# A change to a kernel

A Trainium2 kernel in raw Bass for eight cores. Each change is traced through the code before it is run; then its result is given, and at the end why.

## The inputs

From the reference program:

~~~python
D_MODEL = 1024
BATCH = 1
SEQ = 1024
DEPTH = 1
CHUNK = 64
D_MIX = D_MODEL
HG_WIDTH = D_MIX // 2
DA_WIDTH = D_MIX - HG_WIDTH
HG_HEADS = 4
HG_DK = HG_WIDTH // HG_HEADS
HG_DV = HG_DK
DA_HEADS = 4
DA_DV = DA_WIDTH // DA_HEADS
DA_DH = DA_DV // 2
Q_BLOCK = 128
HG_Q_COLS = HG_HEADS * HG_DK
HG_F_COLS = HG_HEADS * HG_DK
HG_I_COLS = HG_HEADS * HG_DV
HG_G_COLS = HG_HEADS * HG_DV
DA_Q_COLS = DA_HEADS * 2 * DA_DH
DA_K_COLS = DA_HEADS * 2 * DA_DH
DA_V_COLS = DA_HEADS * DA_DV
D_IN = HG_Q_COLS + HG_F_COLS + HG_I_COLS + HG_G_COLS + DA_Q_COLS + DA_K_COLS + DA_V_COLS
D_CAT = HG_HEADS * HG_DV + DA_HEADS * DA_DV
PEER_HEADS = 8
PEER_N_KEYS = 128
PEER_N_EXPERTS = PEER_N_KEYS * PEER_N_KEYS
PEER_D_KEY = 256
PEER_HALF = PEER_D_KEY // 2
PEER_TOPK = 16
TOKEN_BLOCK = 128
RMS_EPS = 1e-6
kernel_name = "hymba_hgrn2_diffattn_peer_block"
_drawn_inputs = setup_inputs
def setup_inputs(seed: int = 0) -> dict:
    key = jax.random.key(seed)
    ks = jax.random.split(key, 16)
    f32 = jnp.float32
    nrm = lambda k, shape, s: jax.random.normal(k, shape, f32) * s
    gain = lambda k, shape: 1.0 + 0.02 * jax.random.normal(k, shape, f32)
    return {
        "x": nrm(ks[0], (BATCH, SEQ, D_MODEL), 1.0),
        "norm_mix_w": gain(ks[1], (DEPTH, D_MODEL)),
        "w_in": nrm(ks[2], (DEPTH, D_MODEL, D_IN), D_MODEL ** -0.5),
        "hgrn_lb_param": nrm(ks[3], (DEPTH + 1, HG_HEADS * HG_DK), 0.5),
        "hgrn_norm_w": gain(ks[4], (DEPTH, HG_DV)),
        "diff_lambda": nrm(ks[5], (DEPTH, 4, DA_DH), 0.1),
        "diff_norm_w": gain(ks[6], (DEPTH, DA_DV)),
        "w_out": nrm(ks[7], (DEPTH, D_CAT, D_MODEL), D_CAT ** -0.5),
        "norm_ffn_w": gain(ks[8], (DEPTH, D_MODEL)),
        "peer_w_query": nrm(ks[9], (DEPTH, D_MODEL, PEER_HEADS * PEER_D_KEY), D_MODEL ** -0.5),
        "peer_sub_keys": nrm(ks[10], (DEPTH, PEER_HEADS, 2, PEER_N_KEYS, PEER_HALF), PEER_HALF ** -0.5),
        "peer_u": nrm(ks[11], (DEPTH, PEER_N_EXPERTS, D_MODEL), D_MODEL ** -0.5),
        "peer_v": nrm(ks[12], (DEPTH, PEER_N_EXPERTS, D_MODEL), 0.5),
        "norm_final_w": gain(ks[13], (D_MODEL,)),
    }
def setup_inputs(seed=0):
    import zlib
    import numpy as np
    out = dict(_drawn_inputs(seed))
    spreads = {}
    factors = {}
    for name, (base, spread) in spreads.items():
        noise = np.random.default_rng([zlib.crc32(name.encode()), seed]).standard_normal(out[name].shape)
        drawn = base * np.exp(spread * noise) if base else spread * noise
        out[name] = __import__('jax').numpy.asarray(drawn.astype(out[name].dtype))
    for name, factor in factors.items():
        out[name] = (out[name] * factor).astype(out[name].dtype)
    return out
~~~

## The kernel

This version passes the check below. Parts that the changes do not touch are left out, as marked.

~~~python
from contextlib import ExitStack
import concourse.bass as bass
import numpy as np
from concourse import mybir
F32 = mybir.dt.float32
F32R = mybir.dt.float32r
U32 = mybir.dt.uint32
ALU = mybir.AluOpType
ACT = mybir.ActivationFunctionType
AX_X = mybir.AxisListType.X
CORES = 8
P = 128
T = 1024
D = 1024
KD = D // P
TT = T // P
HEADS = 4
# ... lines 18 to 21 left out
KEYS = 128
# ... lines 23 to 26 left out
RING = 8
# ... lines 28 to 30 left out
Q_, F_, I_, G_, DQ_, DK_, DV_ = range(7)
ORDER = (F_, Q_, I_, DQ_, DK_, G_, DV_)
GROUPS = [(s, g) for s in ORDER for g in (range(8) if s in (F_, I_, DK_, DV_) else range(1))]
GROUP = {sg: n for n, sg in enumerate(GROUPS)}
# ... lines 35 to 37 left out
def feature_tile(s, g):
    return (g % HEADS, g // HEADS) if s == F_ else (g // 2, g % 2)
def half(i):
    return slice(512 * i, 512 * (i + 1))
def group_bank(n):
    return F_BANKS[n] if n < 8 else (n - 6) % 3
def evacuator(n):
    return "dve" if GROUPS[n][0] in (F_, DK_) else "act"
def evacuated(n):
    return evacuator(n), sum(evacuator(m) == evacuator(n) for m in range(n + 1))
def spread(ap, axis, n):
    ap = ap.unsqueeze(axis)
    shape = list(ap.shape)
    shape[axis] = n
    return ap.broadcast_to(shape)
class Links:
    def __init__(self, eng, sem):
        self.eng, self.sem, self.n = eng, sem, 0
    def __call__(self, ins):
        self.n += 1
        ins.then_inc(self.sem, 1)
        self.eng.wait_ge(self.sem, self.n)
def build(nc, x_t, x_n, w_in, w_out, w_q, sub_t, uv, norm_mix, norm_ffn, norm_ffn_t, norm_fin, lb, hg_norm, da_norm, lam, cst,
          level_masks, key_mask, out):
    with ExitStack() as ctx:
        base = (nc.sbuf_base + 127) // 128 * 128
        def at(name, kb, shape, dt=F32):
            return nc.alloc_sbuf_tensor_at(name, shape, dt, offset=base + int(kb * 1024))
        def sem(name):
            return ctx.enter_context(nc.semaphore(name))
        PS = ctx.enter_context(nc.psum_tensor("PS", [P, 8, 512], F32))
        def bank(b):
            return PS[:, b, :]
        def flat(b, n=2):
            return PS[:, b:b + n, :].rearrange("p a b -> p (a b)")
        def tiles(b, n=1):
            return PS[:, b:b + n, :].rearrange("p a (b c) -> p (a b) c", c=P)
# ... lines 75 to 78 left out
        mix_w = at("mix_w", 3.25, [P, KD])
        lb_in = at("lb_in", 3.3125, [P, 2, HEADS])
# ... lines 81 to 88 left out
        h_ss, h_r, y_bias, y_r = (small[:, 56 + i:57 + i] for i in range(4))
        y_ss = small[:, 60:62]
        l_sum, l_rec, mx, nmx = (small[:, 64 + 8 * i:72 + 8 * i].rearrange("p (h c) -> p h c", c=2) for i in range(4))
        g_nmax, g_sum, g_rec = (small[:, 96 + 8 * i:104 + 8 * i] for i in range(3))
# ... lines 93 to 99 stand in the diff
        SQ = at("SQ", 172, [P, KD, T])
        SSQ = at("SSQ", 164, [P, T])
        F, DK = at("F", 128, [P, HEADS, T]), at("DK", 128, [P, HEADS, T])
        INP, DV = at("INP", 144, [P, TT, 512]), at("DV", 144, [P, TT, 512])
        QRAW = at("QRAW", 204.5, [P, 512])
        Q, DQ, GATE = (at(n, 160 + 2 * i, [P, HEADS, P]) for i, n in enumerate(("Q", "DQ", "GATE")))
        LOGF, KOWN, STATE = (at(n, 166 + 2 * i, [P, HEADS, P]) for i, n in enumerate(("LOGF", "KOWN", "STATE")))
# ... lines 107 to 109 left out
        M = [at(f"M{i}", 199 + 4 * i, [P, 8, P]) for i in range(2)]
        PROD = [at(f"PROD{i}", 181 + 4 * i, [P, T - P]) for i in range(2)]
        KT = at("KT", 190, [P, TT - 1, 512])
        HGJ = at("HGJ", 172, [P, 512])
# ... lines 114 to 133 stand in the diff
        GEXP = at("GEXP", 164.5, [P, SLOTS])
        SU = [at(f"SU{i}", 188 + i, [P, 2, KEYS]) for i in range(2)]
        SU2 = at("SU2", 190, [P, 2, KEYS])
        CAND, CAND2 = at("CAND", 191, [P, TOPK * TOPK]), at("CAND2", 192, [P, TOPK * TOPK])
        EQ, EQ2 = at("EQ", 193, [P, 2, TOPK, TOPK]), at("EQ2", 195, [P, 2, TOPK, TOPK])
        TOPV, TOPI = at("TOPV", 197, [P, 2, TOPK]), at("TOPI", 197.25, [P, 2, TOPK], U32)
        TOPC, TOPP = at("TOPC", 197.5, [P, SLOTS]), at("TOPP", 198, [P, TOPK], U32)
# ... lines 141 to 154 stand in the diff
            sem(n) for n in ("xh", "xl", "sq_done", "ssq_done", "w_hi", "w_used"))
        w_lo = {"pool": sem("w_lo_pool"), "dve": sem("w_lo_dve")}
        rstd_out, q_raw, q_tr, q_own = (sem(n) for n in ("rstd_out", "q_raw", "q_tr", "q_own"))
        set_up, sum_done, root_done, rstd_ready, proj_done = (
            sem(n) for n in ("set_up", "sum_done", "root_done", "rstd_ready", "proj_done"))
        out_of = {"act": sem("evac_act"), "dve": sem("evac_dve")}
        lb_shift, lb_exp = sem("lb_shift"), sem("lb_exp")
        f_sig, f_ready, log_done, kt_ready, kt_tr, kt_out, state_done, state_out = (
            sem(n) for n in ("f_sig", "f_ready", "log_done", "kt_ready", "kt_tr", "kt_out", "state_done", "state_out"))
        hg_diff, hg_exp, hg_q, hg_k, hg_scores, hg_mask, hg_o, hg_root, hg_ready, gate_ready = (
            sem("hg_" + n) for n in ("diff", "exp", "q", "k", "scores", "mask", "o", "root", "ready", "gate"))
        at_s, at_max, at_exp, at_comb, at_tr, at_t, at_o, da_root, da_ready = (
            sem(n) for n in ("at_s", "at_max", "at_exp", "at_comb", "at_tr", "at_t", "at_o", "da_root", "da_ready"))
        wo_hi, wo_lo = sem("wo_hi"), [sem(f"wo_lo{part}") for part in range(2)]
        mt_tr, mt_hi, mt_lo, wo_done, h_ready, h_root, h_tr, hw_out, h_norm = (
            sem(n) for n in ("mt_tr", "mt_hi", "mt_lo", "wo_done", "h_ready", "h_root", "h_tr", "hw_out", "h_norm"))
        q_done, q_out, sc_done, sc_out, su_used, idx_ready, top_ready, g_exp, g_ready = (
            sem(n) for n in ("q_done", "q_out", "sc_done", "sc_out", "su_used", "idx_ready", "top_ready", "g_exp", "g_ready"))
        dot, diag, fma, y_half, y_sq, y_bias_ready, y_root, y_norm = (
            sem(n) for n in ("dot", "diag", "fma", "y_half", "y_sq", "y_bias_ready", "y_root", "y_norm"))
        y_ready = [sem(f"y_ready{i}") for i in range(2)]
        zeros_ready, warm, last_ready, v_last_in = (sem(n) for n in ("zeros_ready", "warm", "last_ready", "v_last_in"))
        act_own, dve_own = sem("act_own"), sem("dve_own")
# ... lines 178 to 191 left out
        def wait_all(eng, waits):
            for semaphore, count in waits:
                eng.wait_ge(semaphore, count)
        def w_free(c):
            before, k = c // KD - 1, c % KD
            if k == KD - 1:
                return proj_done, sum(GROUPS[n][0] in ORDER[:before + 1] for n in range(len(GROUPS)))
            return w_used, before * (KD - 1) + k + 1
        @block.sync
# ... lines 201 to 207 stand in the diff
                sp.dma_start(XRAW[:, k, half(0)], x_t[:, k, half(0)]).then_inc(x_in[k], 16)
            for k in range(KD):
                sp.dma_start(XRAW[:, k, half(1)], x_t[:, k, half(1)]).then_inc(x2_in[k], 16)
            for dst, src in ((consts[:, :], cst), (lb_in[:, :, :], lb), (lam_in[:, :, :], lam), (hg_gain[:, :], hg_norm),
                             (da_gain[:, :], da_norm), (ffn_col[:, :], norm_ffn_t)):
                sp.dma_start(dst, src).then_inc(consts_in, 16)
            for dst, src in ((masks[:, :, :], level_masks), (kmask[:, :], key_mask)):
                sp.dma_start(dst, src).then_inc(masks_in, 16)
# ... lines 216 to 252 stand in the diff
                    if group_bank(m) == group_bank(n):
                        who, count = evacuated(m)
                        pe.wait_ge(out_of[who], count)
                        return
            def project(s, g, between=None):
                n, sec = GROUP[s, g], ORDER.index(s) * KD
# ... lines 259 to 270 left out
            def turn_own(n, b):
                pe.wait_ge(q_raw, n + 1)
                for h in range(HEADS):
                    mm = pe.transpose(tiles(b)[:, h, :], QRAW[:, h * P:(h + 1) * P], ident)
                mm.then_inc(q_tr, 1)
            pe.wait_ge(zeros_ready, 1)
            for _ in range(WARM_UP):
# ... lines 278 to 284 stand in the diff
                    elif j == 1:
                        pe.wait_ge(xl, k + 1)
# ... lines 287 to 293 stand in the diff
            def token_norms():
                pe.wait_ge(rstd_ready, 1)
                for t in range(TT):
                    mm = pe.matmul(tiles(6, 2)[:, t, :], rstd_col[:, 2 * t:2 * t + 1].broadcast_to([P, P]), ident,
                                   start=True, stop=True)
                mm.then_inc(sum_done, 1)
            for k in range(KD):
                pe.wait_ge(xl, KD + k + 1)
# ... lines 302 to 304 left out
            pe.wait_ge(consts_in, 16 * CONSTS)
# ... lines 306 to 312 left out
            def turn_keys(b):
                if b == 0:
                    pe.wait_ge(kt_ready, HEADS)
                elif b >= 4:
                    pe.wait_ge(kt_out, b - 3)
                for h in range(HEADS):
                    mm = pe.transpose(tiles(4 + b % 4)[:, h, :], F[:, h, (b + 1) * P:(b + 2) * P], ident)
# ... lines 320 to 331 left out
            who, count = evacuated(GROUP[I_, 7])
            pe.wait_ge(out_of[who], count)
            pe.wait_ge(kt_out, TT - 1)
            for h in range(HEADS):
                hs = slice(h * P, (h + 1) * P)
                for b in range(TT - 1):
                    mm = pe.matmul(tiles(3)[:, h, :], KT[:, b, hs], INP[:, b + 1, hs], start=b == 0, stop=b == TT - 2)
            mm.then_inc(state_done, 1)
            def hg_score(h):
# ... lines 341 to 344 left out
                if h >= 2:
                    pe.wait_ge(hg_mask, h - 1)
                for l in range(8):
                    k, q = (KL[p][:, l, :], QL[p][:, l + 1, :]) if l < LEVELS else (KOWN[:, h, :], Q[:, h, :])
                    mm = pe.matmul(tiles(4 + 2 * p, 2)[:, l, :], k, q, start=True, stop=True)
                mm.then_inc(hg_scores, 1)
            def hg_output(h):
                p, hs = h % 2, slice(h * P, (h + 1) * P)
                pe.wait_ge(hg_mask, h + 1)
                pe.wait_ge(state_out, 1)
                pe.matmul(tiles(3)[:, h, :], QL[p][:, 1, :], INP[:, 0, hs], start=True, stop=False)
                pe.matmul(tiles(3)[:, h, :], QL[p][:, 0, :], STATE[:, h, :], start=False, stop=True).then_inc(hg_o, 1)
            project(DK_, 0)
            turn_own(1, 7)
            hg_score(0)
            project(DK_, 1)
            pe.wait_ge(q_own, 2)
            hg_score(1)
            project(DK_, 2)
            hg_output(0)
            project(DK_, 3)
            hg_output(1)
            hg_score(2)
            project(DK_, 4)
            hg_score(3)
            project(DK_, 5)
            hg_output(2)
            project(DK_, 6)
            hg_output(3)
            project(DK_, 7)
            project(G_, 0)
            def att_scores(h):
                if h == 0:
                    who, count = evacuated(GROUP[DK_, 7])
                    pe.wait_ge(out_of[who], count)
                else:
                    pe.wait_ge(at_max, 2 * h)
                for i in range(2):
                    for c in range(2):
                        cs = slice(64 * c, 64 * c + 64)
                        mm = pe.matmul(bank(4 + 2 * c + i), DQ[cs, h, :], DK[cs, h, half(i)], start=True, stop=True)
                        if i == 1:
                            mm.then_inc(at_s, 1)
            def att_turn(h):
                pe.wait_ge(at_comb, h + 1)
                if h == 0:
                    pe.wait_ge(at_max, 2 * HEADS)
                elif h >= 2:
                    pe.wait_ge(at_t, h - 1)
                for j in range(TT):
                    mm = pe.transpose(tiles(4 + 2 * (h % 2), 2)[:, j, :], P0[h][:, j * P:(j + 1) * P], ident)
                mm.then_inc(at_tr, 1)
# ... lines 397 to 404 left out
            for h in range(HEADS):
                mm = pe.transpose(tiles(4)[:, h, :], HG[:, h * P:(h + 1) * P], ident)
            mm.then_inc(mt_tr, 1)
            who, count = evacuated(GROUP[DV_, 7])
            pe.wait_ge(out_of[who], count)
            for h in range(HEADS):
                pe.wait_ge(at_t, h + 1)
                for j in range(TT):
                    mm = pe.matmul(tiles(3)[:, h, :], AT[h][:, j, :], DV[:, j, h * P:(h + 1) * P], start=j == 0,
                                   stop=j == TT - 1)
            mm.then_inc(at_o, 1)
            def project_out(part):
                pe.wait_ge(mt_hi, part + 1)
                for i in range(2):
                    pe.wait_ge(wo_hi, 2 * part + i + 1)
                    pe.wait_ge(wo_lo[part], i + 1)
# ... lines 421 to 427 stand in the diff
                        mm = pe.matmul(bank(i), MTL[:, k, :], WOH[part][:, j, half(i)], start=False, stop=k == KD - 1)
                    if part == 1:
                        mm.then_inc(wo_done, 1)
            project_out(0)
            pe.wait_ge(da_ready, 1)
            for h in range(HEADS):
                mm = pe.transpose(tiles(5)[:, h, :], DA[:, h * P:(h + 1) * P], ident)
            mm.then_inc(mt_tr, 1)
            project_out(1)
            for i in range(2):
                pe.wait_ge(h_ready, i + 1)
                for k in range(4 * i, 4 * i + 4):
                    mm = pe.transpose(tiles(4 + i)[:, k % 4, :], H[:, k * P:(k + 1) * P], ident)
                mm.then_inc(h_tr, 1)
            def queries(h):
                if h % 2 == 0:
                    pe.wait_ge(wq_in[h // 2], 16)
                if h >= 2:
                    pe.wait_ge(q_out, h - 1)
                for a in range(2):
                    ms = slice((h % 2) * 256 + a * P, (h % 2) * 256 + (a + 1) * P)
                    for k in range(KD):
                        if h == 0 and a == 0 and k % 4 == 0:
                            pe.wait_ge(hw_out, k // 4 + 1)
# ... lines 452 to 464 stand in the diff
                    for i in range(2):
                        pe.matmul(bank(2 + i), ident, H[:, half(i)], start=True, stop=False)
                pe.wait_ge(diag, n + 1)
                if n == SLOTS - 1:
                    pe.wait_ge(v_last_in, 16)
                for i in range(2):
                    mm = pe.matmul(bank(2 + i), DIAG[n % 4][:, :], UV[n % RING][:, D + i * 512:D + (i + 1) * 512],
# ... lines 472 to 481 left out
        def _(act):
            link = Links(act, act_own)
            def split(c):
                act.wait_ge(w_raw_in[c % KD], 16 * (c // KD + 1))
                if c >= KD:
                    act.wait_ge(*w_free(c))
                act.copy(WH[:, c % KD, :], WRAW[:, c % KD, :]).then_inc(w_hi, 1)
# ... lines 489 to 491 left out
            def take(s, g):
                n = GROUP[s, g]
                act.wait_ge(proj_done, n + 1)
                dst = {I_: INP[:, g, :], DV_: DV[:, g, :], G_: GATE[:, :, :].rearrange("p h e -> p (h e)"), Q_: QRAW[:, :],
                       DQ_: QRAW[:, :]}[s]
                link(act.activation(dst, bank(group_bank(n)), ACT.Silu if s == G_ else ACT.Copy,
                                    scale=rstd_col[:, 2 * g:2 * g + 1]))
                act.sem_inc(out_of["act"], 1)
                if s in (Q_, DQ_):
                    act.sem_inc(q_raw, 1)
            def take_own(n, dst, b, scale):
                act.wait_ge(q_tr, n + 1)
                act.activation(dst[:, :, :], tiles(b), ACT.Copy, scale=scale).then_inc(q_own, 1)
            act.wait_ge(set_up, 1)
            act.activation(spare[:, 0:1], zero, ACT.Square)
            act.wait_ge(mix_in, 16)
# ... lines 508 to 517 stand in the diff
            act.wait_ge(sum_done, 2)
            act.copy(rstd[:, :], flat(6)).then_inc(rstd_out, 1)
            act.wait_ge(lb_shift, 1)
            act.activation(lb_t, lb_t, ACT.Exp).then_inc(lb_exp, 1)
            act.activation(lam_t, lam_t, ACT.Exp).then_inc(lb_exp, 1)
            def forget(h):
                who, count = evacuated(GROUP[F_, HEADS + h])
                act.wait_ge(out_of[who], count)
# ... lines 526 to 532 left out
            act.wait_ge(f_ready, HEADS)
            act.activation(LOGF[:, :, :], LOGF[:, :, :], ACT.Ln).then_inc(log_done, 1)
            def take_keys(b):
                act.wait_ge(kt_tr, b + 1)
                act.copy(KT[:, b, :], bank(4 + b % 4)).then_inc(kt_out, 1)
# ... lines 538 to 548 left out
            split_section(DK_)
# ... lines 550 to 557 left out
            act.activation(STATE[:, :, :], tiles(3), ACT.Copy, scale=-1.0).then_inc(state_out, 1)
            decay(2)
            decay(3)
            act.wait_ge(hg_o, HEADS)
            for h in range(HEADS):
                ins = act.activation(HGJ[:, h * P:(h + 1) * P], tiles(3)[:, h, :], ACT.Square, accum_out=hg_ss[:, h:h + 1])
            link(ins)
            act.activation(hg_r, hg_ss, ACT.Sqrt, bias=eps, scale=1.0 / P).then_inc(hg_root, 1)
# ... lines 566 to 568 left out
            def probabilities(h):
                for c, dst in enumerate((P0[h], P1[h % 2])):
                    act.wait_ge(at_max, 2 * h + c + 1)
                    act.activation(dst[:, :], dst[:, :], ACT.Exp, bias=nmx[:, h, c:c + 1], scale=0.125,
                                   accum_out=l_sum[:, h, c:c + 1]).then_inc(at_exp, 1)
            def take_turned(h):
                act.wait_ge(at_tr, h + 1)
# ... lines 576 to 587 stand in the diff
            for g in range(4):
                take(DV_, 4 + g)
                take_turned(g)
                if g == 1:
# ... lines 592 to 594 left out
            act.copy(MTH[:, 0:4, :], tiles(4)).then_inc(mt_hi, 1)
            act.wait_ge(at_o, 1)
            for h in range(HEADS):
                ins = act.activation(DAJ[:, h * P:(h + 1) * P], tiles(3)[:, h, :], ACT.Square, accum_out=da_ss[:, h:h + 1])
            link(ins)
            act.activation(da_r, da_ss, ACT.Sqrt, bias=eps, scale=1.0 / P).then_inc(da_root, 1)
            act.wait_ge(mt_tr, 2)
            act.copy(MTH[:, 4:8, :], tiles(5)).then_inc(mt_hi, 1)
            act.wait_ge(h_ready, 2)
            link(act.activation(JUNK[0][:, :], H[:, :], ACT.Square, accum_out=h_ss))
            act.activation(h_r, h_ss, ACT.Sqrt, bias=eps, scale=1.0 / D).then_inc(h_root, 1)
            def queries(h):
# ... lines 607 to 609 left out
                act.copy(QT[h % 2][:, :, :], tiles(4 + h % 2)[:, 0:2, :]).then_inc(q_out, 1)
# ... lines 611 to 615 left out
                act.activation(SU[h % 2][:, :, :], tiles(6 + h % 2)[:, 0:2, :], ACT.Copy, scale=h_r).then_inc(sc_out, 1)
# ... lines 617 to 621 left out
            def slot(n):
# ... lines 623 to 627 left out
                link(act.activation(COEF[:, ns], GELU[:, ns], ACT.Copy, scale=GW[:, ns]))
                if n >= 4:
                    act.wait_ge(fma, n - 3)
                act.activation(DIAG[n % 4][:, :], ident, ACT.Copy, scale=COEF[:, ns]).then_inc(diag, 1)
# ... lines 632 to 635 left out
            act.activation(YJ[:, half(0)], bank(2), ACT.Square, accum_out=y_ss[:, 0:1]).then_inc(y_sq, 1)
            act.wait_ge(fma, SLOTS)
            link(act.activation(YJ[:, half(1)], bank(3), ACT.Square, accum_out=y_ss[:, 1:2]))
            act.wait_ge(y_bias_ready, 1)
            act.activation(y_r, y_ss[:, 1:2], ACT.Sqrt, bias=y_bias, scale=1.0 / D).then_inc(y_root, 1)
            act.wait_ge(y_norm, 1)
            act.activation(Y[:, half(0)], Y[:, half(0)], ACT.Copy, scale=y_r).then_inc(y_ready[0], 1)
        @block.vector
        def _(dve):
            link = Links(dve, dve_own)
            dve.memset(SSQ[:, 0:P], 0.0).then_inc(zeros_ready, 1)
            dve.memset(zero, 0.0)
# ... lines 648 to 655 stand in the diff
                low_tokens(k, 1)
                if k:
                    dve.wait_ge(sq_done, k + 1)
                    if k == 1:
# ... lines 660 to 665 left out
            dve.wait_ge(consts_in, 16 * CONSTS)
            link(dve.tensor_tensor(lb_t[:, 0:4], lb_in[:, 0, :], lb_in[:, 1, :], ALU.max))
            link(dve.tensor_tensor(lb_t[:, 4:8], lb_in[:, 1, :], lb_t[:, 0:4], ALU.subtract))
            link(dve.tensor_tensor(lb_t[:, 0:4], lb_in[:, 0, :], lb_t[:, 0:4], ALU.subtract))
            for r in range(2):
                link(dve.tensor_tensor(lam_in[:, 2 * r, :], lam_in[:, 2 * r, :], lam_in[:, 2 * r + 1, :], ALU.mult))
# ... lines 672 to 676 left out
            link(dve.tensor_scalar(da_gain[:, :], da_gain[:, :], 1.0 - LAMBDA_INIT, None, ALU.mult))
# ... lines 678 to 680 left out
            def split_section(s):
                for k in DVE_CHUNKS:
                    dve.wait_ge(w_hi, ORDER.index(s) * KD + k + 1)
                    dve.tensor_tensor(WL[:, k, :], WRAW[:, k, :], WH[:, k, :].bitcast(F32), ALU.subtract
                                      ).then_inc(w_lo["dve"], 1)
            def take(s, g):
                n = GROUP[s, g]
                dve.wait_ge(proj_done, n + 1)
                h, ts = feature_tile(s, g)
                dst = (F if s == F_ else DK)[:, h, half(ts)]
                dve.tensor_tensor(dst, bank(group_bank(n)), rstd[:, half(ts)], ALU.mult).then_inc(out_of["dve"], 1)
# ... lines 692 to 698 left out
            link(dve.tensor_tensor(lbs, lb_t[:, 0:4], one_lb, ALU.mult))
            link(dve.tensor_scalar(one_lb, lbs, -1.0, 1.0, ALU.mult, ALU.add))
            link(dve.tensor_tensor(lams, lam_t[:, 0:1], lam_t[:, 1:2], ALU.subtract))
            link(dve.tensor_scalar(lams, lams, LAMBDA_INIT, None, ALU.add))
            split_section(I_)
            for h in range(HEADS):
                dve.wait_ge(f_sig, h + 1)
                link(dve.tensor_scalar(F[:, h, :], F[:, h, :], one_lb[:, h:h + 1], lbs[:, h:h + 1], ALU.mult, ALU.add))
                dve.tensor_copy(LOGF[:, h, :], F[:, h, 0:P])
                dve.tensor_scalar(KOWN[:, h, :], F[:, h, 0:P], -1.0, 1.0, ALU.mult, ALU.add).then_inc(f_ready, 1)
                prod = PROD[h % 2]
                dve.memset(prod[:, 0:1], 1.0)
                link(dve.tensor_tensor_scan(prod[:, 1:T - P], F[:, h, P:T - 1], zero.broadcast_to([P, T - P - 1]), 1.0,
                                            ALU.mult, ALU.add))
                dve.scalar_tensor_tensor(out=F[:, h, P:T], in0=F[:, h, P:T], scalar=1.0, in1=prod[:, :],
                                         op0=ALU.subtract, op1=ALU.mult).then_inc(kt_ready, 1)
            def differences(h):
# ... lines 716 to 722 left out
                for l in range(LEVELS):
                    m = 64 >> l
                    view = b.rearrange("p (a m) -> p a m", m=2 * m)
                    ins = dve.tensor_tensor(d[:, 1 + l, :].rearrange("p (a m) -> p a m", m=2 * m), view,
                                            view[:, :, m - 1:m].broadcast_to([P, P // (2 * m), 2 * m]), ALU.subtract)
                link(ins)
                dve.scalar_tensor_tensor(out=d[:, :, :], in0=d[:, :, :], scalar=-1.0, in1=d[:, :, :], op0=ALU.mult,
                                         op1=ALU.min).then_inc(hg_diff, 1)
            def decayed_queries(h):
# ... lines 732 to 734 left out
                else:
                    dve.wait_ge(kt_ready, HEADS)
                dve.tensor_tensor(QL[h % 2][:, :, :], E[h % 2][:, :, :], spread(Q[:, h, :], 1, 8), ALU.mult).then_inc(hg_q, 1)
            def mask(h):
# ... lines 739 to 742 left out
                link(dve.tensor_tensor(M[p][:, :, :], tiles(4 + 2 * p, 2), masks[:, :, :], ALU.mult))
                dve.reduce_sum(QL[p][:, 1, :], M[p][:, :, :].rearrange("p l t -> p t l"), AX_X).then_inc(hg_mask, 1)
# ... lines 745 to 747 left out
            split_section(DK_)
            dve.wait_ge(masks_in, 32)
# ... lines 750 to 753 left out
            take(DK_, 0)
            mask(0)
            take(DK_, 1)
            differences(2)
            mask(1)
            take(DK_, 2)
            decayed_queries(2)
            differences(3)
            take(DK_, 3)
            decayed_queries(3)
            mask(2)
            take(DK_, 4)
            mask(3)
            take(DK_, 5)
            take(DK_, 6)
            split_section(G_)
            take(DK_, 7)
# ... lines 771 to 774 left out
            for h in range(HEADS):
                ins = dve.scalar_tensor_tensor(out=HG[:, h * P:(h + 1) * P], in0=tiles(3)[:, h, :], scalar=hg_r[:, h:h + 1],
                                               in1=GATE[:, h, :], op0=ALU.mult, op1=ALU.mult)
            ins.then_inc(hg_ready, 1)
            def maxima(h):
                for c, dst in enumerate((P0[h], P1[h % 2])):
                    dve.wait_ge(at_s, 2 * h + c + 1)
                    link(dve.tensor_tensor_reduce(out=dst[:, :], in0=flat(4 + 2 * c), in1=kmask[:, :], op0=ALU.add,
                                                  op1=ALU.max, scale=1.0, scalar=LOWEST, accum_out=mx[:, h, c:c + 1]))
                    dve.tensor_scalar(nmx[:, h, c:c + 1], mx[:, h, c:c + 1], -0.125, None, ALU.mult).then_inc(at_max, 1)
            def combine(h):
                dve.wait_ge(at_exp, 2 * h + 2)
                link(dve.reciprocal(l_rec[:, h, :], l_sum[:, h, :]))
                link(dve.tensor_scalar(l_rec[:, h, 1:2], l_rec[:, h, 1:2], lams, None, ALU.mult))
                link(dve.tensor_scalar(P1[h % 2][:, :], P1[h % 2][:, :], l_rec[:, h, 1:2], None, ALU.mult))
                ins = dve.scalar_tensor_tensor(out=P0[h][:, :], in0=P0[h][:, :], scalar=l_rec[:, h, 0:1], in1=P1[h % 2][:, :],
                                               op0=ALU.mult, op1=ALU.subtract)
# ... lines 792 to 794 left out
            for h in range(1, HEADS):
                maxima(h)
                combine(h - 1)
            combine(HEADS - 1)
            def low_mixed(part):
                dve.wait_ge(mt_hi, part + 1)
                ks = slice(4 * part, 4 * part + 4)
# ... lines 802 to 808 stand in the diff
            link(dve.reciprocal(da_r, da_r))
            for h in range(HEADS):
                ins = dve.scalar_tensor_tensor(out=DA[:, h * P:(h + 1) * P], in0=tiles(3)[:, h, :], scalar=da_r[:, h:h + 1],
# ... lines 812 to 818 stand in the diff
            for i in range(2):
                dve.wait_ge(h_tr, i + 1)
                dve.tensor_tensor(HWT[:, 4 * i:4 * i + 4, :], tiles(4 + i), spread(ffn_col[:, 4 * i:4 * i + 4], 2, P),
                                  ALU.mult).then_inc(hw_out, 1)
# ... lines 823 to 825 left out
            link(dve.scalar_tensor_tensor(out=N2[:, :], in0=H[:, :], scalar=h_r, in1=ffn_w[:, :], op0=ALU.mult,
                                          op1=ALU.mult))
            def top16(src, src2, vals, idx):
                for s, v in zip(src, vals):
                    ins = dve.max(v[:, 0:8], s)
                link(ins)
                for s, s2, v in zip(src, src2, vals):
# ... lines 833 to 836 left out
                for s, v, i in zip(src, vals, idx):
# ... lines 838 to 843 left out
            def keys_at(places, n, width, shift):
# ... lines 845 to 850 left out
                link(dve.tensor_tensor(eq2, eq, spread(KEYF[:, :, 0:width], 2, n), ALU.mult))
                link(dve.reduce_sum(KSUM[:, :, 0:n], eq2, AX_X))
            def first_picks():
# ... lines 854 to 867 left out
                dve.scalar_tensor_tensor(out=IDX[:, 0:n], in0=KSUM[:, 0, 0:n], scalar=float(KEYS), in1=KSUM[:, 1, 0:n],
                                         op0=ALU.mult, op1=ALU.add).then_inc(idx_ready, 1)
            def picks(h):
# ... lines 871 to 883 left out
                dve.tensor_scalar(g_nmax[:, h:h + 1], TOPC[:, h * TOPK:h * TOPK + 1], -1.0, None, ALU.mult
# ... lines 885 to 887 left out
                dve.scalar_tensor_tensor(out=IDX[:, h * TOPK + new:(h + 1) * TOPK], in0=KSUM[:, 0, new:], scalar=float(KEYS),
                                         in1=KSUM[:, 1, new:], op0=ALU.mult, op1=ALU.add).then_inc(idx_ready, 1)
                if h == PEER_HEADS - 1:
                    link(dve.scalar_tensor_tensor(out=LAST_F[:, :], in0=KSUM[:, 0, TOPK - 1:], scalar=float(KEYS),
                                                  in1=KSUM[:, 1, TOPK - 1:], op0=ALU.mult, op1=ALU.add))
                    dve.tensor_scalar(LAST[:, 0:1], LAST_F[:, :], 2.0, None, ALU.mult)
                    dve.tensor_scalar(LAST[:, 1:2], LAST_F[:, :], 2.0, 1.0, ALU.mult, ALU.add).then_inc(last_ready, 1)
                dve.wait_ge(g_exp, h + 1)
                link(dve.reciprocal(g_rec[:, h:h + 1], g_sum[:, h:h + 1]))
                link(dve.tensor_scalar(GW[:, hs], GEXP[:, hs], g_rec[:, h:h + 1], None, ALU.mult))
                dve.sem_inc(g_ready, 1)
            def slot(n):
                dve.wait_ge(uv_in[n % RING], 16 * (n // RING + 1))
                if n >= 2:
                    dve.wait_ge(dot, n - 1)
                dve.scalar_tensor_tensor(out=JUNK[n % 2][:, :], in0=UV[n % RING][:, 0:D], scalar=1.0, in1=N2[:, :],
                                         op0=ALU.mult, op1=ALU.mult, accum_out=DOT[:, n:n + 1]).then_inc(dot, 1)
            for what, n in peer_steps():
                if what == "picks":
# ... lines 907 to 912 stand in the diff
            dve.wait_ge(y_root, 1)
            dve.reciprocal(y_r, y_r).then_inc(y_norm, 1)
            dve.wait_ge(y_norm, 1)
            dve.scalar_tensor_tensor(out=Y[:, half(1)], in0=bank(3), scalar=y_r, in1=fin_w[:, half(1)], op0=ALU.mult,
                                     op1=ALU.mult).then_inc(y_ready[1], 1)
        @block.gpsimd
        def _(pool):
            def split_section(s):
                for k in range(KD):
                    if s == F_ or k not in DVE_CHUNKS:
                        pool.wait_ge(w_hi, ORDER.index(s) * KD + k + 1)
                        pool.tensor_tensor(WL[:, k, :], WRAW[:, k, :], WH[:, k, :].bitcast(F32), ALU.subtract
                                           ).then_inc(w_lo["pool"], 1)
            def decayed_keys(h):
# ... lines 927 to 930 left out
                pool.tensor_tensor(KL[h % 2][:, :, :], E[h % 2][:, 1:8, :], spread(KOWN[:, h, :], 1, LEVELS), ALU.mult
                                   ).then_inc(hg_k, 1)
            for s in (F_, Q_, I_, DQ_, DK_):
                split_section(s)
            for h in range(HEADS):
                decayed_keys(h)
            split_section(G_)
            split_section(DV_)
            who, count = evacuated(GROUP[G_, 0])
            pool.wait_ge(out_of[who], count)
# ... lines 941 to 947 stand in the diff
                if n == 0:
                    pool.wait_ge(idx_ready, 1)
                elif n == TOPK // 2 or n % TOPK == 0:
                    pool.wait_ge(idx_ready, n // TOPK + 2)
                if n >= RING:
                    pool.wait_ge(fma, n - RING + 1)
                if n < SLOTS - 1:
                    pool.indirect_dma_start(UV[n % RING][:, :], None, uv, bass.IndirectOffsetOnAxis(ap=IDX[:, n:n + 1], axis=0)
                                            ).then_inc(uv_in[n % RING], 16)
                else:
                    pool.wait_ge(last_ready, 1)
                    single = uv.rearrange("e (a d) -> (e a) d", a=2)
                    for i, arrived in enumerate((uv_in[n % RING], v_last_in)):
                        pool.indirect_dma_start(UV[n % RING][:, i * D:(i + 1) * D], None, single,
                                                bass.IndirectOffsetOnAxis(ap=LAST[:, i:i + 1], axis=0)).then_inc(arrived, 16)
def kernel(x, norm_mix_w, w_in, hgrn_lb_param, hgrn_norm_w, diff_lambda, diff_norm_w, w_out, norm_ffn_w,
           peer_w_query, peer_sub_keys, peer_u, peer_v, norm_final_w):
    import concourse.bacc as bacc
# ... lines 966 to 971 stand in the diff
    level_masks = np.zeros((P, 8, P), np.float32)
    for l in range(LEVELS):
        m = 64 >> l
        same = t[:, None] // (2 * m) == t[None, :] // (2 * m)
        level_masks[:, l] = same & (t[None, :] % (2 * m) >= m) & (t[:, None] % (2 * m) < m)
    level_masks[:, 7] = np.eye(P)
# ... lines 978 to 985 stand in the diff
        "norm_ffn": everywhere(norm_ffn_w[0]), "norm_fin": everywhere(norm_final_w),
        "lb": np.ascontiguousarray(np.asarray(hgrn_lb_param).reshape(2, HEADS, P).transpose(2, 0, 1)),
        "hg_norm": everywhere(hgrn_norm_w[0]), "da_norm": everywhere(diff_norm_w[0]),
        "lam": everywhere(diff_lambda[0]), "cst": cst.astype(np.float32), "level_masks": level_masks,
    }
    ins = []
    for c in range(CORES):
        own, before = x[c * P:(c + 1) * P], c * P
        laid = np.concatenate([own, x[:before][::-1], np.zeros((T - P - before, D), np.float32)])
        key_mask = np.zeros((P, T), np.float32)
        key_mask[:CHUNK, CHUNK:P] = HIDDEN
        key_mask[:, P + before:] = HIDDEN
        ins.append(dict(same_for_all, x_t=rows(laid.T), x_n=np.ascontiguousarray(own), key_mask=key_mask))
    nc = bacc.Bacc("TRN2", target_bir_lowering=False, num_devices=CORES)
    args = {n: nc.dram_tensor(n, a.shape, F32, kind="ExternalInput").ap() for n, a in ins[0].items()}
    out = nc.dram_tensor("out", (P, D), F32, kind="ExternalOutput").ap()
    build(nc, **args, out=out)
    r = run_bass_kernel_spmd(nc, ins, core_ids=list(range(CORES)))
    return np.concatenate([r.results[c]["out"] for c in range(CORES)]).reshape(1, T, D)
~~~

## The check

Each version is built for the chip and then run in the instruction-level simulator with its race detector on. The run must end, and the outputs must be finite and agree with the reference within bounds. A version can fail by a data race, a semaphore race, a deadlock, NaN or inf, wrong values, a read of memory that it has not written, or a refusal by the build. The simulator fills memory that was never written with NaN and refuses most reads of bytes that still belong to an earlier tile.

## Change 1, to the kernel above

~~~diff
--- before.py
+++ after.py
@@ -93,7 +93,7 @@
         masks = at("masks", 4, [P, 8, P])
         kmask = at("kmask", 8, [P, T])
         rstd = at("rstd", 12, [P, T])
-        XH, XL = at("XH", 16, [P, KD, T], F32R), at("XL", 48, [P, KD, T], F32R)
+        XH, XL = at("XH", 16, [P, 2, KD, 512], F32R), at("XL", 48, [P, 2, KD, 512], F32R)
         WH, WL = at("WH", 80, [P, KD, 512], F32R), at("WL", 96, [P, KD, 512], F32R)
         WRAW = at("WRAW", 112, [P, KD, 512])
         XRAW = at("XRAW", 128, [P, KD, T])
@@ -114,20 +114,20 @@
         P0 = [at(f"P0{h}", 172 + 4 * h, [P, T]) for h in range(HEADS)]
         P1 = [at(f"P1{i}", 188 + 4 * i, [P, T]) for i in range(2)]
         AT = [at(f"AT{h}", 128 + 4 * h, [P, TT, P]) for h in range(HEADS)]
-        DAJ = at("DAJ", 188, [P, 512])
+        DAJ = at("DAJ", 192, [P, 512])
         HG, DA = at("HG", 166, [P, 512]), at("DA", 162, [P, 512])
-        MTH, MTL = at("MTH", 168, [P, KD, P], F32R), at("MTL", 192, [P, KD, P], F32R)
-        WO = [at(f"WO{i}", 16 + 32 * i, [P, KD, T]) for i in range(2)]
-        WOL = [at(f"WOL{i}", 16 + 32 * i, [P, KD, T], F32R) for i in range(2)]
+        MTH, MTL = at("MTH", 168, [P, KD, P], F32R), at("MTL", 188, [P, KD, P], F32R)
+        WO = [at(f"WO{i}", 16 + 32 * i, [P, KD, 512]) for i in range(2)]
+        WOL = [at(f"WOL{i}", 16 + 32 * i, [P, KD, 512], F32R) for i in range(2)]
         WOH = [at(f"WOH{i}", kb, [P, 4, D], F32R) for i, kb in enumerate((112, 80))]
         H, N2 = at("H", 128, [P, D]), at("N2", 132, [P, D])
         JUNK = [at(f"JUNK{i}", 136 + 4 * i, [P, D]) for i in range(2)]
-        XN, ffn_w, fin_w = (at(n, 144 + 4 * i, [P, D]) for i, n in enumerate(("XN", "ffn_w", "fin_w")))
+        XN, ffn_w, fin_w = (at(n, 195.75 + 4 * i, [P, D]) for i, n in enumerate(("XN", "ffn_w", "fin_w")))
         HWT = at("HWT", 156, [P, KD, P])
-        WQ = [at(f"WQ{i}", kb, [P, KD, 512]) for i, kb in enumerate((96, 172, 112, 80))]
-        SUB = at("SUB", 8, [P, 16, P])
-        QT = [at(f"QT{i}", 4 + i, [P, 2, P]) for i in range(2)]
-        DIAG = [at(f"DIAG{i}", 6 + i / 2, [P, P]) for i in range(4)]
+        WQ = [at(f"WQ{i}", kb, [P, KD, 512]) for i, kb in enumerate((96, 172, 32, 64))]
+        SUB = [at(f"SUB{i}", kb, [P, 8, P]) for i, kb in enumerate((12, 4))]
+        QT = [at(f"QT{i}", 8 + i, [P, 2, P]) for i in range(2)]
+        DIAG = [at(f"DIAG{i}", 10 + i / 2, [P, P]) for i in range(4)]
         IDX = at("IDX", 160, [P, SLOTS], U32)
         GW, DOT, COEF = (at(n, 160.5 + i / 2, [P, SLOTS]) for i, n in enumerate(("GW", "DOT", "COEF")))
         GELU = at("GELU", 164, [P, SLOTS])
@@ -141,14 +141,15 @@
         KEYF, ABU = at("KEYF", 198.25, [P, 2, TOPK]), at("ABU", 198.5, [P, 2, TOPK], U32)
         ABF, KSUM = at("ABF", 198.75, [P, 2, TOPK]), at("KSUM", 199, [P, 2, TOPK])
         LAST_F, LAST = at("LAST_F", 199.25, [P, 1]), at("LAST", 199.3125, [P, 2], U32)
-        UV = [at(f"UV{i}", 16 + 8 * i, [P, 2 * D]) for i in range(RING)]
-        Y, YJ = at("Y", 80, [P, D]), at("YJ", 84, [P, D])
+        UV = [at(f"UV{i}", kb, [P, 2 * D]) for i, kb in enumerate((16, 24, 48, 56, 80, 88, 112, 120))]
+        Y, YJ = at("Y", 96, [P, D]), at("YJ", 100, [P, D])
         x2_in = [sem(f"x2_in{k}") for k in range(KD)]
-        mix_in, consts_in, masks_in, x_own_in, sub_in, out_done = (
-            sem(n) for n in ("mix_in", "consts_in", "masks_in", "x_own_in", "sub_in", "out_done"))
+        mix_in, consts_in, masks_in, x_own_in, fin_in, out_done = (
+            sem(n) for n in ("mix_in", "consts_in", "masks_in", "x_own_in", "fin_in", "out_done"))
         x_in = [sem(f"x_in{k}") for k in range(KD)]
         w_raw_in = [sem(f"w_raw_in{k}") for k in range(KD)]
-        wo_in = sem("wo_in")
+        wo_in = [sem(f"wo_in{i}") for i in range(2)]
+        sub_in = [sem(f"sub_in{i}") for i in range(2)]
         wq_in = [sem(f"wq_in{i}") for i in range(4)]
         uv_in = [sem(f"uv_in{i}") for i in range(RING)]
         xh, xl, sq_done, ssq_done, w_hi, w_used = (
@@ -201,7 +202,7 @@
         def _(sp):
             def load_w(c):
                 s, k = ORDER[c // KD], c % KD
-                sp.dma_start(WRAW[:, k, :], w_in[:, k, s * 512:(s + 1) * 512]).then_inc(w_raw_in[k], 16)
+                sp.dma_start(WRAW[:, k, :], w_in[:, s, k, :]).then_inc(w_raw_in[k], 16)
             sp.dma_start(mix_w[:, :], norm_mix).then_inc(mix_in, 16)
             for k in range(KD):
                 load_w(k)
@@ -216,37 +217,40 @@
             for c in range(KD, 7 * KD):
                 wait_all(sp, low_parts(c - KD))
                 load_w(c)
+            sp.wait_ge(hg_mask, HEADS)
+            for dst, src in ((XN, x_n), (ffn_w, norm_ffn)):
+                sp.dma_start(dst[:, :], src).then_inc(x_own_in, 16)
+            sp.dma_start(SUB[1][:, :, :], sub_t[:, 1, :, :]).then_inc(sub_in[1], 16)
+            sp.dma_start(fin_w[:, :], norm_fin).then_inc(fin_in, 16)
+            who, count = evacuated(GROUP[DK_, 7])
+            sp.wait_ge(out_of[who], count)
+            sp.dma_start(SUB[0][:, :, :], sub_t[:, 0, :, :]).then_inc(sub_in[0], 16)
             sp.wait_ge(proj_done, GROUP[DV_, 3] + 1)
             for i in range(2):
-                sp.dma_start(WO[i][:, :, 0:512], w_out[:, :, half(i)]).then_inc(wo_in, 16)
+                sp.dma_start(WO[i][:, :, :], w_out[:, i, :, :]).then_inc(wo_in[i], 16)
             sp.wait_ge(proj_done, len(GROUPS))
-            sp.dma_start(WQ[0][:, :, :], w_q[:, :, 0:512]).then_inc(wq_in[0], 16)
-            sp.wait_ge(at_tr, HEADS)
-            sp.dma_start(SUB[:, :, :], sub_t).then_inc(sub_in, 16)
-            sp.wait_ge(at_o, 1)
-            for dst, src in ((XN, x_n), (ffn_w, norm_ffn), (fin_w, norm_fin)):
-                sp.dma_start(dst[:, :], src).then_inc(x_own_in, 16)
-            for i in range(1, 4):
-                if i == 2:
-                    sp.wait_ge(wo_done, 2)
-                sp.dma_start(WQ[i][:, :, :], w_q[:, :, i * 512:(i + 1) * 512]).then_inc(wq_in[i], 16)
+            for i in (0, 1, 2, 3):
+                if i == 1:
+                    sp.wait_ge(at_tr, HEADS)
+                sp.dma_start(WQ[i][:, :, :], w_q[:, i, :, :]).then_inc(wq_in[i], 16)
             for i in range(2):
                 sp.wait_ge(y_ready[i], 1)
                 sp.dma_start(out[:, half(i)], Y[:, half(i)]).then_inc(out_done, 16)
             sp.wait_ge(out_done, 32)
         @block.tensor
         def _(pe):
-            def passes(k):
-                return ((WH[:, k, :], XH[:, k, :]), (WH[:, k, :], XL[:, k, :]), (WL[:, k, :], XH[:, k, :]))
+            def passes():
+                return (WH, XH), (WH, XL), (WL, XH)
             def product(n, k):
                 s, g = GROUPS[n]
-                for j, (w, x) in enumerate(passes(k)):
+                for j, (w, x) in enumerate(passes()):
                     first, last = k == 0 and j == 0, k == KD - 1 and j == 2
                     if s in (F_, DK_):
                         h, ts = feature_tile(s, g)
-                        mm = pe.matmul(bank(group_bank(n)), w[:, h * P:(h + 1) * P], x[:, half(ts)], start=first, stop=last)
+                        mm = pe.matmul(bank(group_bank(n)), w[:, k, h * P:(h + 1) * P], x[:, ts, k, :], start=first, stop=last)
                     else:
-                        mm = pe.matmul(bank(group_bank(n)), x[:, g * P:(g + 1) * P], w, start=first, stop=last)
+                        mm = pe.matmul(bank(group_bank(n)), x[:, g // 4, k, g % 4 * P:(g % 4 + 1) * P], w[:, k, :], start=first,
+                                       stop=last)
                 return mm
             def wait_bank(n):
                 for m in range(n - 1, -1, -1):
@@ -278,7 +282,7 @@
                 mm = pe.matmul(PS[:, 7, 0:P], SSQ[:, 0:P], SSQ[:, 0:P], start=True, stop=True)
             mm.then_inc(warm, 1)
             for k in range(KD):
-                for j, (w, x) in enumerate(passes(k)):
+                for j, (w, x) in enumerate(passes()):
                     if j == 0:
                         pe.wait_ge(w_hi, k + 1)
                         pe.wait_ge(xh, k + 1)
@@ -287,7 +291,7 @@
                     else:
                         wait_all(pe, low_parts(k))
                     for n in range(FIRST):
-                        mm = pe.matmul(bank(group_bank(n)), w[:, n * P:(n + 1) * P], x[:, half(0)],
+                        mm = pe.matmul(bank(group_bank(n)), w[:, k, n * P:(n + 1) * P], x[:, 0, k, :],
                                        start=k == 0 and j == 0, stop=k == KD - 1 and j == 2)
                         if k == KD - 1 and j == 2:
                             mm.then_inc(proj_done, 1)
@@ -421,7 +425,7 @@
                     for j in range(4):
                         k = 4 * part + j
                         pe.matmul(bank(i), MTH[:, k, :], WOH[part][:, j, half(i)], start=k == 0, stop=False)
-                        pe.matmul(bank(i), MTH[:, k, :], WOL[i][:, k, 0:512], start=False, stop=False)
+                        pe.matmul(bank(i), MTH[:, k, :], WOL[i][:, k, :], start=False, stop=False)
                     pe.wait_ge(mt_lo, part + 1)
                     for j in range(4):
                         k = 4 * part + j
@@ -452,13 +456,13 @@
                         mm = pe.matmul(tiles(4 + h % 2)[:, a, :], WQ[h // 2][:, k, ms], HWT[:, k, :], start=k == 0,
                                        stop=k == KD - 1)
                 mm.then_inc(q_done, 1)
-                if h == 0:
-                    pe.wait_ge(sub_in, 16)
+                if h % 4 == 0:
+                    pe.wait_ge(sub_in[h // 4], 16)
                 if h >= 2:
                     pe.wait_ge(sc_out, h - 1)
                 pe.wait_ge(q_out, h + 1)
                 for a in range(2):
-                    mm = pe.matmul(tiles(6 + h % 2)[:, a, :], QT[h % 2][:, a, :], SUB[:, 2 * h + a, :], start=True, stop=True)
+                    mm = pe.matmul(tiles(6 + h % 2)[:, a, :], QT[h % 2][:, a, :], SUB[h // 4][:, 2 * (h % 4) + a, :], start=True, stop=True)
                 mm.then_inc(sc_done, 1)
             def slot(n):
                 if n == 0:
@@ -508,10 +512,10 @@
             for k in range(KD):
                 split(k)
                 act.wait_ge(x_in[k], 16)
-                act.activation(XH[:, k, half(0)], XRAW[:, k, half(0)], ACT.Copy, scale=mix_w[:, k:k + 1]).then_inc(xh, 1)
+                act.activation(XH[:, 0, k, :], XRAW[:, k, half(0)], ACT.Copy, scale=mix_w[:, k:k + 1]).then_inc(xh, 1)
             for k in range(KD):
                 act.wait_ge(x2_in[k], 16)
-                act.activation(XH[:, k, half(1)], XRAW[:, k, half(1)], ACT.Copy, scale=mix_w[:, k:k + 1]).then_inc(xh, 1)
+                act.activation(XH[:, 1, k, :], XRAW[:, k, half(1)], ACT.Copy, scale=mix_w[:, k:k + 1]).then_inc(xh, 1)
                 act.activation(SQ[:, k, :], XRAW[:, k, :], ACT.Square).then_inc(sq_done, 1)
             act.wait_ge(sum_done, 1)
             act.activation(rstd_col, PS[:, 7, 0:16], ACT.Sqrt, bias=eps, scale=1.0 / D).then_inc(root_done, 1)
@@ -576,12 +580,13 @@
                 act.copy(AT[h][:, :, :], tiles(4 + 2 * (h % 2), 2)).then_inc(at_t, 1)
             def split_out(part):
                 if part == 0:
-                    act.wait_ge(wo_in, 32)
                     wait_all(act, low_parts(7 * KD - 1))
                 else:
                     act.wait_ge(proj_done, len(GROUPS))
                 for i in range(2):
-                    act.copy(WOH[part][:, :, half(i)], WO[i][:, 4 * part:4 * part + 4, 0:512]).then_inc(wo_hi, 1)
+                    if part == 0:
+                        act.wait_ge(wo_in[i], 16)
+                    act.copy(WOH[part][:, :, half(i)], WO[i][:, 4 * part:4 * part + 4, :]).then_inc(wo_hi, 1)
             for g in range(4):
                 take(DV_, g)
                 probabilities(g)
@@ -648,8 +653,8 @@
             dve.memset(eps, EPS).then_inc(set_up, 1)
             def low_tokens(k, i):
                 dve.wait_ge(xh, i * KD + k + 1)
-                dve.scalar_tensor_tensor(out=XL[:, k, half(i)], in0=XRAW[:, k, half(i)], scalar=mix_w[:, k:k + 1],
-                                         in1=XH[:, k, half(i)].bitcast(F32), op0=ALU.mult, op1=ALU.subtract).then_inc(xl, 1)
+                dve.scalar_tensor_tensor(out=XL[:, i, k, :], in0=XRAW[:, k, half(i)], scalar=mix_w[:, k:k + 1],
+                                         in1=XH[:, i, k, :].bitcast(F32), op0=ALU.mult, op1=ALU.subtract).then_inc(xl, 1)
             for k in range(KD):
                 low_tokens(k, 0)
             for k in range(KD):
@@ -802,7 +807,7 @@
                 dve.tensor_tensor(MTL[:, ks, :], tiles(4 + part), MTH[:, ks, :].bitcast(F32), ALU.subtract).then_inc(mt_lo, 1)
             for i in range(2):
                 dve.wait_ge(wo_hi, 2 + i + 1)
-                dve.tensor_tensor(WOL[i][:, 4:8, 0:512], WO[i][:, 4:8, 0:512], WOH[1][:, :, half(i)].bitcast(F32),
+                dve.tensor_tensor(WOL[i][:, 4:8, :], WO[i][:, 4:8, :], WOH[1][:, :, half(i)].bitcast(F32),
                                   ALU.subtract).then_inc(wo_lo[1], 1)
             low_mixed(0)
             dve.wait_ge(da_root, 1)
@@ -812,7 +817,7 @@
                                                in1=da_gain[:, :], op0=ALU.mult, op1=ALU.mult)
             ins.then_inc(da_ready, 1)
             low_mixed(1)
-            dve.wait_ge(x_own_in, 48)
+            dve.wait_ge(x_own_in, 32)
             for i in range(2):
                 dve.wait_ge(wo_done, i + 1)
                 dve.tensor_tensor(H[:, half(i)], bank(i), XN[:, half(i)], ALU.add).then_inc(h_ready, 1)
@@ -907,6 +912,7 @@
                     picks(n)
                 elif what == "slot":
                     slot(n)
+            dve.wait_ge(fin_in, 16)
             dve.wait_ge(y_sq, 1)
             dve.tensor_scalar(y_bias, y_ss[:, 0:1], 1.0 / D, EPS, ALU.mult, ALU.add).then_inc(y_bias_ready, 1)
             dve.tensor_tensor(Y[:, half(0)], bank(2), fin_w[:, half(0)], ALU.mult)
@@ -941,7 +947,7 @@
             pool.tensor_tensor(GATE[:, :, :], GATE[:, :, :], spread(hg_gain[:, :], 1, HEADS), ALU.mult).then_inc(gate_ready, 1)
             for i in range(2):
                 pool.wait_ge(wo_hi, i + 1)
-                pool.tensor_tensor(WOL[i][:, 0:4, 0:512], WO[i][:, 0:4, 0:512], WOH[0][:, :, half(i)].bitcast(F32), ALU.subtract
+                pool.tensor_tensor(WOL[i][:, 0:4, :], WO[i][:, 0:4, :], WOH[0][:, :, half(i)].bitcast(F32), ALU.subtract
                                    ).then_inc(wo_lo[0], 1)
             pool.wait_ge(wo_done, 2)
             for n in range(SLOTS):
@@ -966,6 +972,8 @@
     from concourse.bass_utils import run_bass_kernel_spmd
     def rows(a):
         return np.ascontiguousarray(np.asarray(a).reshape(-1, P, a.shape[-1]).transpose(1, 0, 2))
+    def columns(a):
+        return np.ascontiguousarray(rows(a).reshape(P, KD, -1, 512).transpose(0, 2, 1, 3))
     def everywhere(a):
         return np.ascontiguousarray(np.broadcast_to(np.asarray(a), (P,) + a.shape))
     t = np.arange(P)
@@ -978,8 +986,8 @@
     cst = np.concatenate([np.eye(P), np.ones((P, P)), np.broadcast_to(np.arange(TOPK), (P, TOPK))], axis=1)
     x = np.asarray(x)[0]
     same_for_all = {
-        "w_in": rows(w_in[0]), "w_out": rows(w_out[0]), "w_q": rows(peer_w_query[0]),
-        "sub_t": np.ascontiguousarray(np.asarray(peer_sub_keys)[0].reshape(16, KEYS, P).transpose(2, 0, 1)),
+        "w_in": columns(w_in[0]), "w_out": columns(w_out[0]), "w_q": columns(peer_w_query[0]),
+        "sub_t": np.ascontiguousarray(np.asarray(peer_sub_keys)[0].reshape(16, KEYS, P).transpose(2, 0, 1).reshape(P, 2, 8, KEYS)),
         "uv": np.concatenate([np.asarray(peer_u)[0], np.asarray(peer_v)[0]], axis=1),
         "norm_mix": np.ascontiguousarray(np.asarray(norm_mix_w)[0].reshape(KD, P).T),
         "norm_ffn_t": np.ascontiguousarray(np.asarray(norm_ffn_w)[0].reshape(KD, P).T),
~~~

### Trace

1. Hunks in order.
   - XH, XL become `[P, 2, KD, 512]` at 16 and 48 KiB.
   - DAJ moves 188→192 and MTL 192→188. WO and WOL shrink to 16 KiB each.
   - XN, ffn_w, fin_w move from 144.. to 195.75, 199.75, 203.75. WQ[2], WQ[3] move to 32 and 64.
   - SUB splits into 12 and 4. QT moves to 8 and 9, DIAG to 10..12.
   - UV goes to 16, 24, 48, 56, 80, 88, 112, 120. Y and YJ go to 96 and 100.
   - Semaphores: `fin_in` is new; `wo_in` and `sub_in` become pairs.
   - The sync queue loads XN, ffn_w, SUB, fin_w much earlier and WQ in a new order.
   - The PE, ACT, DVE and Pool hunks reindex XH/XL, WO, SUB. `x_own_in` is awaited at 32, and a `fin_in` wait is added.
   - The host lays out `columns` and a reshaped `sub_t`.

2. Host layouts. `rows(w_in)` is [128, 8, 3584]; `columns` reshapes it to [128, 8, 7, 512] and transposes to [128, 7, 8, 512], so `w_in[:, s, k, :]` equals the old slice `s*512:(s+1)*512` of row tile k. w_out gives [128, 2, 8, 512] and w_q [128, 4, 8, 512], matching `w_out[:, i, :, :]` and `w_q[:, i, :, :]`. `sub_t` [128, 16, 128] becomes [128, 2, 8, 128]; head 5 reads `SUB[1][:, 2 + a, :]`, which is old row 10 + a. These agree.

3. XH/XL indexing. Token tile g = 5 reads `x[:, 1, k, 128:256]`, that is tokens 640 to 767, as before. ACT writes `XH[:, 0, k, :]` then `XH[:, 1, k, :]`, and DVE writes `XL[:, i, k, :]`. Each written half is [P, 512], the shape of `XRAW[:, k, half(i)]`. The xh and xl counts are unchanged. Operand shapes and values hold.

4. Does loading WO at 16–32 and 48–64 destroy tokens still needed? The wait is `proj_done, GROUP[DV_, 3] + 1`. DV groups 4 to 7 read half 1, at 32–48 and 64–80. Half 0 has been read by then, since PE completes matmuls in order. No clash.

5. WO semaphores. `wo_in[0]` and `wo_in[1]` each receive one 16. ACT waits for each before its part 0 copy, and part 1 follows those waits on ACT. DVE and Pool read WO only after `wo_hi`, which rises after the copies. Covered.

6. WQ. WQ[0] at 96–112 replaces WL after all projections. WQ[1] at 172–188 replaces the four P0 tiles, and `at_tr, HEADS` comes after their last transposes. WQ[2] 32–48 and WQ[3] 64–80 replace half 1 of XH and XL after `proj_done, len(GROUPS)`. The removed `wo_done` wait is not needed here, since WOH[1] at 80–96 and WOH[0] at 112–128 no longer lie under WQ.

7. UV covers WO[0], WO[1], WOH[1], WOH[0]; Pool waits `wo_done, 2` before any gather. WQ[2] and WQ[3] lie outside UV. Y/YJ at 96–104 reuse WQ[0], whose PE reads precede the slot matmuls that `fma` counts. Closed.

8. SUB, QT, DIAG. SUB[1] at 4–8 replaces masks. The last reader is the DVE multiply in `mask(3)`, linked before the reduce that raises hg_mask to 4. SUB[0] at 12–16 replaces rstd after the DK group 7 evacuation, the last `rstd` multiply. QT and DIAG lie under kmask at 8–12, read last by `maxima(3)`, before any query reaches ACT through hw_out. These are ordered.

9. DAJ and MTL. DAJ 192–194 lies in P1[1]. ACT waits `at_o`, which follows at_t 4, at_tr 4 and at_comb 4, so `combine(3)` is done. MTL 188–192 is P1[0], last used in `combine(2)` on DVE, and `low_mixed` writes MTL only after its wait on `mt_hi`, which follows at_tr 4 and at_comb 4. Both are safe.

10. The early loads: which tenants do 195.75–207.75 have after `sp.wait_ge(hg_mask, HEADS)`? KT (190–204) is read before `state_done`, which precedes the score matmuls on PE. M (199–207) is finished at hg_mask 4. QRAW (204.5–206.5) was last read by `turn_own(1, 7)`, before head 3's scores. EQ2 and TOPV come after H on DVE. Those tenants are clear.

11. P1 remains: `P1 = [at(f"P1{i}", 188 + 4 * i, [P, T]) ...]`. Each tile is 1024 × 4 = 4096 bytes, so P1[1] spans 196608 to 200704 beyond base. XN starts at 195.75 × 1024 = 200448 and ends at 204544. The overlap is 256 bytes per partition: P1[1] columns 960–1023 and XN columns 0–63, on all 128 partitions.

12. Is P1[1] already dead when XN is loaded? hg_mask reaches 4 in `mask(3)`, issued on DVE before `take(DK_, 5)`. `maxima(1)` comes later and writes `out=dst[:, :]`, all 1024 columns, to P1[1]. ACT then exponentiates the tile in place and `combine(1)` scales it; head 3 repeats this. So all P1[1] use comes after the load has been released.

13. Does anything order the DMA before or after those writes? XN's completion is `x_own_in`; its printed wait is `dve.wait_ge(x_own_in, 32)`, after `low_mixed(1)`, hence after `combine(3)`. SP waits for hg_mask before issuing, and none of its waits up to there covers P1[1]'s writers. The DMA start is ordered, but its landing is ordered with none of P1[1]'s writers. The Trainium skill's DMA page makes the full completion semaphore the sign that data has landed. Lines 792–794 are left out; no printed line there or elsewhere closes this. The removed `sp.wait_ge(at_o, 1)` used to stand before XN's load.

14. Consequence if the DMA lands early, its likely timing: `maxima(1)` and `combine(3)` overwrite XN columns 0–63 with attention values, and `H = bank(i) + XN` becomes wrong. If it lands during the attention of heads 1 or 3, the probabilities can be damaged too. Values are wrong, but the unordered pair of writes itself is present on every schedule.

15. Remaining places. `fin_in` is awaited by DVE before the first fin_w read. `x_own_in` at 32 matches two loads. The top end is 207.75 × 1024 = 212736 bytes beyond base, against about 208 KiB = 212992; base and the builder's limit are not shown, so this sum cannot be finished. E, KL and QL are in left-out lines.

16. Ranking: the unordered XN DMA against the DVE and ACT accesses to P1[1] is met while attention runs, before outputs can be compared. The forecast is that the race detector reports it; wrong values would be the consequence behind it, and a build refusal over space is a lesser possibility.

Verdict before the run: it fails with a data race (chance of passing: 4 in 100).

### Result

The version failed with a data race.

~~~text
RaceCondition: Single-core race (core 0)
WRITE(P11_96) without proper synchronization with prior op WRITE(XN_116) that updates x_own_in to 16, but this WRITE only waited on x_own_in >= 0. The prior op is SDMA packets on HWDGE queue of SP (qSPDynamicHW) engines 0,1,2,3,4,5,6,7,8,9,10,11,12,13,14,15 (#81 on engine 0).
Prior Instruction I-337 :  SP DMACopy wait:S[hg_mask]>=4 out=[dt.float32@XN_116_set:[[1024, 128], [1, 1024]]] in=[dt.float32@x_n_set:[[1024, 128], [1, 1024]]] queue=qSPDynamicHW mode=Copy oob_is_err=True cce_op=AluOpType.bypass single_packet=False ant_dge_precooked=True  update:S[x_own_in]+=16
Current Instruction I-3939 : DVE TENSOR_TENSOR_REDUCE_ADD_MAX wait:S[at_s]>=4 out=[dt.float32@P11_96_set:[[1024, 128], [1, 1024]], dt.float32@small_55_set+83:[[144, 128], [1, 1]]] in=[dt.float32@PS_set+3072:[[4096, 128], [1, 1024]], dt.float32@kmask_58_set:[[1024, 128], [1, 1024]], -300000000000000000000000000000000000000, 1] isa_opcode=174 verify=True op_name=TENSOR_TENSOR_REDUCE_ADD_MAX rd1_en=True subdim=0 shape=CustomDveShape.TTSS imm2=0.0 row=1 perf_max=0 stateful=False 
~~~

## Trying a fix

Steps 11 to 13 found this fault. XN_116, loaded by SP after `hg_mask` 4, overlaps P11_96 by 256 bytes; DVE's `at_s` 4 is `maxima(1)`, with `x_own_in` at 0. XN must be loaded after `combine(3)`; `at_tr` 4 implies that, whereas moving the trio up needs space not shown.

~~~diff
--- before.py
+++ after.py
@@ -219,6 +219,5 @@
                 load_w(c)
             sp.wait_ge(hg_mask, HEADS)
-            for dst, src in ((XN, x_n), (ffn_w, norm_ffn)):
-                sp.dma_start(dst[:, :], src).then_inc(x_own_in, 16)
+            sp.dma_start(ffn_w[:, :], norm_ffn).then_inc(x_own_in, 16)
             sp.dma_start(SUB[1][:, :, :], sub_t[:, 1, :, :]).then_inc(sub_in[1], 16)
             sp.dma_start(fin_w[:, :], norm_fin).then_inc(fin_in, 16)
@@ -233,4 +232,5 @@
                 if i == 1:
                     sp.wait_ge(at_tr, HEADS)
+                    sp.dma_start(XN[:, :], x_n).then_inc(x_own_in, 16)
                 sp.dma_start(WQ[i][:, :, :], w_q[:, i, :, :]).then_inc(wq_in[i], 16)
             for i in range(2):
~~~

After `at_tr` 4 every access to P1[1] by `maxima`, the exponentials and `combine` is complete, and DAJ ends at 194 KiB, below XN. The count stays two loads and 32, no address changes, the new place reuses a wait that SP already had, and DVE waits for `x_own_in` only after `combine(3)`, so no deadlock arises. The early loads of ffn_w, SUB and fin_w stay. The remaining risk is a second fault in the other moved tiles that the first one hid, likely only where left-out lines place E, KL or QL. Chance of passing: 87 in 100.

The patched version passed the check.

The passing run confirms that the late `XN` load clears the race and that the check finds no second fault behind it; it was not run on a chip. The patch cures the fault: every `P1[1]` access now precedes the load. It gives up only `XN`'s early issue, while `ffn_w`, `SUB` and `fin_w` stay early. That `at_tr` 4 implies the end of `combine(3)` rests on left-out lines 792 to 794, where `at_comb` is likely raised.

## Why change 1 failed

The deciding rule rests on the Trainium skill's DMA page: once a load's full completion count has arrived, its data has landed, so a compute read or write of its bytes that is ordered neither before its issue nor after its completion is a race. Before the change, `XN` stood at 144 KiB, clear of `P1`, and was issued after `at_o`.

A chip would be harmed: even a load that lands early has its first 64 columns overwritten by attention values before `H` adds `XN`. That is read from the code; not run on a chip.

The trace in hindsight. The forecast was right, by the real cause. Steps 11 to 13 decided it, and they hold. Step 13 noted left-out lines; the message shows that they hold no wait on `x_own_in` that covers this write. Step 1's "WQ in a new order" is loose: the WQ tiles are still loaded 0 to 3; the waits and the other loads around them change.

Step 14's wrong values were not seen, since the check stopped at the race. Step 15 left the space total open: the simulator reached instruction I-3939, so the build accepted the layout. The left-out E, KL and QL placements were not settled by the failure; the patched version keeps `ffn_w` and `fin_w` early at 199.75 and 203.75, and no race was reported.

To carry over. When a change moves a buffer and also issues its load earlier, work out its byte range to the fraction of a KiB against every tile still read or written after the load's new issue point. If the old tile is still in use there, issue the load after its last use. If a later tile takes the bytes, find what orders its first write after the load's completion and after the last read of the loaded data.
